# A change to a kernel

A Trainium2 kernel in raw Bass for eight cores. Each change is traced through the code before it is run; then its result is given, and at the end why.

## The inputs

From the reference program:

~~~python
D_MODEL = 1024
BATCH = 8
SEQ = 4096
DEPTH = 1
CHUNK = 64
SUB = 16
N_SUB = CHUNK // SUB
HG_DK = 128
HG_HEADS = D_MODEL // HG_DK
HG_DV = D_MODEL // HG_HEADS
HG_WIDTH = HG_HEADS * HG_DK
HG_VWIDTH = HG_HEADS * HG_DV
CONV_WIDTH = D_MODEL
CONV_TAPS = 31
FFN_HIDDEN = -(-8 * D_MODEL // (3 * 256)) * 256
DEEPNORM_ALPHA = (2 * DEPTH) ** 0.25
DEEPNORM_BETA = (8 * DEPTH) ** -0.25
LN_EPS = 1e-5
IN_WIDTH = 2 * HG_WIDTH + 2 * HG_VWIDTH + 2 * CONV_WIDTH + 2 * D_MODEL
IN_SPLITS = [HG_WIDTH,
             2 * HG_WIDTH,
             2 * HG_WIDTH + HG_VWIDTH,
             2 * HG_WIDTH + 2 * HG_VWIDTH,
             2 * HG_WIDTH + 2 * HG_VWIDTH + CONV_WIDTH,
             2 * HG_WIDTH + 2 * HG_VWIDTH + 2 * CONV_WIDTH,
             2 * HG_WIDTH + 2 * HG_VWIDTH + 2 * CONV_WIDTH + D_MODEL]
kernel_name = "hgrn2_conformer_conv_gated_hybrid"
def setup_inputs(seed: int = 0) -> dict:
    key = jax.random.key(seed)
    ks = jax.random.split(key, 20)
    f32 = jnp.float32
    def nrm(k, shape, scale):
        return jax.random.normal(k, shape, f32) * scale
    return {
        "x": jax.random.normal(ks[0], (BATCH, SEQ, D_MODEL), f32),
        "w_in": nrm(ks[1], (DEPTH, D_MODEL, IN_WIDTH), D_MODEL ** -0.5),
        "lb_param": nrm(ks[2], (DEPTH + 1, HG_WIDTH), 0.1),
        "hg_norm_g": 1.0 + nrm(ks[3], (DEPTH, HG_DV), 0.01),
        "w_hg_out": nrm(ks[4], (DEPTH, HG_VWIDTH, D_MODEL), HG_VWIDTH ** -0.5),
        "conv_w": nrm(ks[5], (DEPTH, CONV_TAPS, CONV_WIDTH), CONV_TAPS ** -0.5),
        "conv_b": nrm(ks[6], (DEPTH, CONV_WIDTH), 0.01),
        "conv_ln_g": 1.0 + nrm(ks[7], (DEPTH, CONV_WIDTH), 0.01),
        "conv_ln_b": nrm(ks[8], (DEPTH, CONV_WIDTH), 0.01),
        "w_conv_out": nrm(ks[9], (DEPTH, CONV_WIDTH, D_MODEL), CONV_WIDTH ** -0.5),
        "w_out": nrm(ks[10], (DEPTH, D_MODEL, D_MODEL), D_MODEL ** -0.5 * DEEPNORM_BETA),
        "ln1_g": 1.0 + nrm(ks[11], (DEPTH, D_MODEL), 0.01),
        "ln1_b": nrm(ks[12], (DEPTH, D_MODEL), 0.01),
        "w_ffn_in": nrm(ks[13], (DEPTH, D_MODEL, 2 * FFN_HIDDEN), D_MODEL ** -0.5),
        "w_ffn_out": nrm(ks[14], (DEPTH, FFN_HIDDEN, D_MODEL), FFN_HIDDEN ** -0.5 * DEEPNORM_BETA),
        "ln2_g": 1.0 + nrm(ks[15], (DEPTH, D_MODEL), 0.01),
        "ln2_b": nrm(ks[16], (DEPTH, D_MODEL), 0.01),
    }
~~~

## The kernel

This version passes the check below. Parts that the changes do not touch are left out, as marked.

~~~python
import numpy as np
from contextlib import ExitStack
import concourse.bass as bass
import concourse.mybir as mybir
from concourse.bass_utils import run_bass_kernel_spmd
F32 = mybir.dt.float32
BF16 = mybir.dt.bfloat16
AF = mybir.ActivationFunctionType
ALU = mybir.AluOpType
D = 1024
NH = 8
FFN = 2816
NFF = FFN // 128
# ... lines 14 to 18 left out
SEQ = 4096
TS = 512
NT = SEQ // TS
NB = SEQ // 128
NSTEP = 4 * NT
TW = 158
CG = 16
UW = 33
# ... lines 27 to 30 left out
KH = NFF // 2
WPROD = ("P1", "P4", "P2", "P6", "P7", "P5", "P3")
NWS = len(WPROD) * KH
# ... lines 34 to 40 left out
NCAST = 21
NCASTS = NCAST + 4
# ... lines 43 to 45 left out
CSTEPS = NSTEP - 4
def conv_plan():
# ... lines 48 to 62 left out
    for g in range(8, CG):
        units.append([("c", 3 * CG + g)])
    lead, rest = units[:4], units[4:]
    steps = []
    for s in range(NSTEP + 1):
        a, b = [min(len(rest), len(rest) * k // CSTEPS) for k in (s, s + 1)]
        mine = rest[a:b]
        where = ("q", "og", "k", "k2", "v") if len(mine) > 4 else ("q", "og", "k", "k2")
        here = {w: [] for w in ("f", "q", "og", "k", "k2", "v")}
        for i, turn in enumerate(mine):
# ... lines 73 to 81 stand in the diff
    return [u for turn in lead for u in turn], steps
class Sbuf:
# ... lines 84 to 88 left out
    def at(self, name, off, shape, dt):
        nb = 4 if dt == F32 else 2
        for d in shape[1:]:
            nb *= d
        assert self.base + off + nb <= self.end, (name, self.base + off + nb - self.end)
        self.n += 1
        return self.nc.alloc_sbuf_tensor_at(f"sb_{name}_{self.n}", shape, dt, offset=self.base + off)
def pages(nbytes):
    return (nbytes + PAGE - 1) // PAGE * PAGE
def build_nc():
    nc = bass.Bass("TRN2", target_bir_lowering=False)
    def din(name, shape):
        return nc.dram_tensor(name, shape, F32, kind="ExternalInput").ap()
# ... lines 102 to 110 left out
    out_d = nc.dram_tensor("out", [SEQ, D], F32, kind="ExternalOutput").ap()
    w2b_d = nc.dram_tensor("w2b", [NW2, 128, 4096], BF16).ap()
    w2f_d = din("w2f", [128, 4 * KH * 512])
    ws_d = nc.dram_tensor("ws", [128, (NWS + KH) * 512], BF16).ap()
    xtb_d = nc.dram_tensor("xtb", [NT, 128, 8, TS], BF16).ap()
# ... lines 116 to 120 left out
    A = Sbuf(nc)
    es = ExitStack()
    with es:
# ... lines 124 to 139 left out
        slots = [A.at(f"W{i}", wo + i * 8192, [128, 8, 512], BF16) for i in range(5)]
        ro = take(65536)
        xT = A.at("xT", ro, [128, NT, 8, TS], BF16)
        uo = take(2 * 256 * UW * 2)
        ub = [A.at(f"u{i}", uo + i * 256 * UW * 2, [128, 64, UW, 4], BF16) for i in range(2)]
        to = take(2 * 5120)
# ... lines 146 to 157 left out
        og = [A.at(f"og{p}", take(2048), [128, 2, TS], BF16) for p in range(2)]
# ... lines 159 to 169 left out
        def sub(start, end):
            c = [start]
            def f(name, shape, dt):
                nb = 4 if dt == F32 else 2
# ... lines 174 to 181 left out
        inU = sub(uo, to)
        inT = sub(to, fo)
        inF = sub(fo, A.end - A.base)
        lnt = inR("lnt", [128, 4, D], F32)
        actb = inR("actb", [128, NFF, TS], BF16)
        R0 = inR("R0", [128, 4, D], F32)
# ... lines 188 to 194 stand in the diff
        un = inU("un", [128, 8, TS], BF16)
        on2o = uo + 24576
        on2 = inU("on2", [128, 8, TS], BF16)
        Hsum = A.at("Hs", on2o, [128, 4, 4, 256], BF16)
        mixed = A.at("mixed", wo + 3 * 8192, [128, 8, TS], BF16)
        scb = [inT(f"b{i}", [128, TS], BF16) for i in range(2)]
        cmean = inT("cmean", [128, TS], F32)
        crstd = inT("crstd", [128, TS], F32)
        scr = [inT(f"q{i}", [128, TS], F32) for i in range(4)]
# ... lines 204 to 209 left out
        stt_ = [inF(f"st{i}", [128, 64], F32) for i in range(4)]
        snap = [scr[0], scr[1], scr[2], inF("s7b", [128, TS], F32)]
        gate12 = inF("g12", [128, 256], F32)
        Rb = [R0, R1]
# ... lines 214 to 218 left out
        def sem(name):
            return es.enter_context(nc.semaphore(name))
        p_f, p_q, p_t, p_a, p_og, p_k, p_o, p_v, p_m = [sem("p_" + n) for n in ("f", "q", "t", "a", "og", "k", "o", "v", "m")]
# ... lines 222 to 259 left out
        def rows2(i):
            return (2, 3, 0, 1) if i else (0, 1, 2, 3)
# ... lines 262 to 265 left out
        def plan_bank(key, who, at=None):
# ... lines 267 to 277 left out
        for sc in SECT:
# ... lines 279 to 326 left out
        def filled(key):
            return PUSE[key][0] + 1
        def emptied(key):
            return (a_p2 if PUSE[key][1] == "a" else d_p2), PUSE[key][2]
# ... lines 331 to 337 left out
        WSEQ, WFINAL = [], []
        for sc in SECT:
# ... lines 340 to 349 left out
            elif sc[0] == "f1":
                for n in range(NPB):
                    WSEQ += [(sc, 10 + n), (sc, 200 + n)]
                    P, k = SUMSEQ[4 * n + 3]
                    WFINAL += [("1P4", i, n), ("1" + P, i, k)]
            elif i == 0:
                WSEQ += [(sc, b) for b in range(21, 27)]
                WFINAL += [("f2", i, 3, k // 3) for k in range(6)]
            else:
# ... lines 359 to 367 stand in the diff
        SLAT, MLAT = {}, {}
        for i in range(1, NT):
            for n in range(NPB + 1):
                for C, back in (("C21", 1), ("C12", 2), ("C22", 1), ("C11", 0)):
                    if 0 <= n - back < NPB:
                        SLAT[C, i, n - back] = len(SLAT) + 1
                for C, back in (("C21", 1), ("C22", 1), ("C11", 0)):
# ... lines 375 to 381 stand in the diff
            up, low = RAWROWS[("B11", "B12")[k]], RAWROWS[("B21", "B22")[k]]
            RAWPARTS[21 + 3 * k] = [(0, up, 8)]
            RAWPARTS[22 + 3 * k] = [(0, up + 8, 3), (3, low, 5)]
# ... lines 385 to 391 stand in the diff
        a_p2, d_p2 = sem("a_p2"), sem("d_p2")
        LNSEQ = [("l1", 0, tb) for tb in range(4)]
        for i in range(1, NT):
            LNSEQ += [("l1", i, tb) for tb in range(4)] + [("l2", i - 1, tb) for tb in rows2(i - 1)]
        LNSEQ += [("l2", NT - 1, tb) for tb in rows2(NT - 1)]
        L2AT = {(i, tb): 4 * i + n for i in range(NT) for n, tb in enumerate(rows2(i))}
        LNAT = {k: n + 1 for n, k in enumerate(LNSEQ)}
        TAIL = {(NSTEP - 3, 0): ("m", 0), (NSTEP - 3, 1): ("m", 1), (NSTEP - 2, 0): ("c", 0), (NSTEP - 2, 1): ("m", 2),
                (NSTEP - 1, 0): ("m", 3), (NSTEP - 1, 1): ("m", 4), (NSTEP, 0): ("m", 5), (NSTEP, 1): ("m", 6),
                (NSTEP, 2): ("m", 7)}
# ... lines 402 to 408 stand in the diff
        m_cp = [sem(f"m_cp{k}") for k in range(4)]
        m_o = [sem(f"m_o{k}") for k in range(2)]
        def h_of(i):
            return xT2 if i == NT - 1 else hT
        def hidden_done(e, i):
            if i == 0:
                e.wait_ge(p_p2, filled(("fu", 0, NFF - 1)))
                e.wait_ge(*emptied(("fu", 0, NFF - 1)))
            else:
                e.wait_ge(p_p2, filled(("1P3", i, NPB - 1)))
                e.wait_ge(*emptied(("1P3", i, NPB - 1)))
                e.wait_ge(d_ml, MLAT["C22", i, NPB - 1])
        def glu_x(q, blk):
            return (blk,) if q < 3 else (2 * (blk % 16), 2 * (blk % 16) + 1)
        def x_here(e, t):
            if t == 0:
                e.wait_ge(a_x0, 8)
            elif t < 3:
                e.wait_ge((d_x1, d_x2)[t - 1], 2)
            else:
                e.wait_ge(m_x[t], 32)
# ... lines 430 to 441 left out
        def tensor_program(e):
# ... lines 443 to 446 left out
            def c_units(units):
                for u in units:
# ... lines 449 to 452 left out
                    if kind == "g":
                        q, blk = divmod(n, NB)
                        W = slots[SLOT1[8 + q]]
# ... lines 456 to 493 left out
            def pair_product(i, P, n):
                key, h = ("1" + P, i, n), h_of(i)
                if P in RAWAT:
                    W = quarter(w_here(WIDX[("f1", i), 10 + n]), RAWAT[P])
                else:
                    g = SUMAT[P, n]
                    W = quarter(w_here(WIDX[("f1", i), 200 + g // 4]), g % 4)
# ... lines 501 to 536 left out
            def tail(s, k):
                what, j = TAIL.get((s, k), ("", 0))
# ... lines 539 to 661 left out
            for sc in SECT[1:]:
                i = sc[1]
                if sc[0] in ("mb", "m"):
                    for j in range(8):
                        n = WIDX[sc, j]
                        W = w_here(n)
# ... lines 668 to 700 left out
                elif sc[0] == "f1":
                    halves = True
                    for jj in range(NFF):
                        if jj % 2 == 0:
                            W = w_here(WIDX[sc, 10 + jj // 2])
# ... lines 706 to 733 left out
                else:
                    for m, P in enumerate(WPROD):
                        for g in range(m * KH // 8, ((m + 1) * KH - 1) // 8 + 1):
                            w_here(WIDX[sc, 100 + g])
                        for q in range(2):
# ... lines 739 to 747 left out
                            for kc in range(KH):
                                r = m * KH + kc
                                W = slots[WSLOT[WIDX[sc, 100 + r // 8]]]
# ... lines 751 to 761 left out
        def scalar_program(e):
# ... lines 763 to 832 left out
            def tail(s, k):
                what, j = TAIL.get((s, k), ("", 0))
# ... lines 835 to 917 left out
            for sc in SECT[1:]:
                i = sc[1]
                if sc[0] in ("mb", "m"):
                    for j in range(8):
                        for k, c in enumerate(branches(sc[0], j)):
                            n = j if sc[0] == "mb" else 2 * j + k
                            key = ("mg", i, j, c)
                            e.wait_ge(p_p2, filled(key))
                            if n >= 4:
                                e.wait_ge(d_mx, 8 * i + (j - 3 if sc[0] == "mb" else j - 1))
                            e.activation(out=scr[n % 4][:], in_=pbank(key), func=AF.Tanh, scale=0.5).then_inc(a_p2, 1)
                        if sc[0] == "mb" and 1 <= j < 5:
                            for jj in (2 * j - 2, 2 * j - 1):
                                e.wait_ge(o_e, 3 * NSTEP)
                                e.wait_ge(d_kb, 2 * NSTEP)
                                conv_square(1, jj, conv_scratch(1, 1, jj))
                        if sc[0] == "mb" and j == 6:
                            conv_mean(1)
                        if sc[0] == "mb" and j == 7:
# ... lines 937 to 981 left out
                elif sc[0] == "f1":
                    nxt = i + 2 < NT
                    for jj in range(NFF):
                        key = ("fg", i, jj)
                        e.wait_ge(p_p2, filled(key))
                        if jj >= 3:
                            e.wait_ge(*emptied(("fu", i, jj - 3)))
# ... lines 989 to 999 left out
                        if nxt and jj >= 18:
# ... lines 1001 to 1007 stand in the diff
                        rows_bf16(i + 1, tb)
        def vector_program(e):
            def c_units(units):
                for kind, n in units:
# ... lines 1012 to 1026 left out
                    elif n % 2 == 1:
# ... lines 1028 to 1030 left out
                        e.tensor_scalar(out=yst[n % 3][:, :, ::-1], in0=ps.rearrange("p (a b) -> p a b", a=4), scalar1=0.5,
                                        scalar2=None, op0=ALU.mult, op1=ALU.bypass).then_inc(d_y, 1)
# ... lines 1033 to 1049 left out
            def row_sums(i):
                h = h_of(i)
                B = lambda k, l: h[:, 4 * k:4 * k + 4, 256 * l:256 * l + 256]
                T1, T2, T3, T4 = [Hsum[:, k] for k in range(4)]
# ... lines 1054 to 1061 left out
            def pair_sums(n):
                k = WIDX[("f1", 0), 10 + n]
                W = slots[WSLOT[k]][:].rearrange("p a b -> p (a b)")
# ... lines 1065 to 1076 left out
            def add_bank(P, i, n):
                of = {"P2": "P1", "P4": "P6", "P5": "P7"}[P]
                key, c = ("1" + P, i, n), snap_of(of, n)
                e.wait_ge(p_p2, filled(key))
                e.wait_ge(*emptied(("1" + of, i, n)))
                e.tensor_tensor(out=c[:], in0=c[:], in1=pbank(key), op=ALU.add).then_inc(d_p2, 1)
            def hidden_sum(C, i, n):
# ... lines 1084 to 1086 left out
                e.tensor_tensor(out=actb[:, j, t:t + 256], in0=c[:, 0:256], in1=c[:, 256:512], op=ALU.mult).then_inc(d_ml, 1)
            def hidden_psum(i, n):
                e.wait_ge(a_sl, SLAT["C12", i, n])
                e.tensor_tensor(out=actb[:, 2 * n, 256:512], in0=gate12[:], in1=pbank(("1P3", i, n))[:, 256:512],
                                op=ALU.mult).then_inc(d_p2, 1)
            def conv_norm(i, j):
                e.wait_ge(a_c, 2 * i + 2)
                e.wait_ge(a_cq, 8 * i + 8)
                e.scalar_tensor_tensor(out=cpre[:, j, :], in0=cpre[:, j, :], scalar=cb[:, j:j + 1], in1=cmean[:],
                                       op0=ALU.add, op1=ALU.subtract).then_inc(d_cn, 1)
                e.wait_ge(d_cn, 2 * (8 * i + j) + 1)
# ... lines 1098 to 1105 stand in the diff
                e.tensor_scalar(out=st[:, 14:15], in0=st[:, 13:14], scalar1=(4.0 if what == "l1" else 1.0) * LN_EPS,
                                scalar2=None, op0=ALU.add, op1=ALU.bypass).then_inc(d_st, 1)
            def row_norm(i, tb):
                n, st, r = LNAT["l1", i, tb], stt_[tb], Rb[i % 2][:, tb, :]
                e.wait_ge(m_lnt, 16)
                e.scalar_tensor_tensor(out=r, in0=r, scalar=st[:, 12:13], in1=lnt[:, 0, :], op0=ALU.subtract,
                                       op1=ALU.mult).then_inc(d_ln, 1)
                e.wait_ge(d_ln, 2 * (4 * i + tb) + 1)
# ... lines 1114 to 1151 stand in the diff
                S = [Ssum[:, k] for k in range(4)]
                for k in which:
                    if k == 0:
                        hidden_done(e, i)
                        if i + 2 < NT:
                            e.wait_ge(a_un, 8 * (i + 3))
# ... lines 1158 to 1162 left out
            def part_out(P, i, q):
                key, R = (P, i, q), Rb[i % 2]
                e.wait_ge(p_p2, filled(key))
# ... lines 1166 to 1170 left out
                def more(tb, nb, prior):
                    r = R[:, tb, nb * 512:(nb + 1) * 512]
                    e.wait_ge(*emptied((prior, i, q)))
# ... lines 1174 to 1190 left out
            def tail(s, k):
                what, j = TAIL.get((s, k), ("", 0))
# ... lines 1193 to 1345 left out
            for sc in SECT[1:]:
# ... lines 1347 to 1373 left out
                elif sc[0] == "op":
# ... lines 1375 to 1377 left out
                    R = Rb[i % 2]
# ... lines 1379 to 1416 left out
                elif sc[0] == "f1":
                    nxt = i + 2
                    for jj in range(NFF):
                        e.wait_ge(*emptied(("fg", i, jj)))
                        e.wait_ge(p_p2, filled(("fu", i, jj)))
                        e.tensor_tensor(out=actb[:, jj, :], in0=scr[jj % 3][:], in1=pbank(("fu", i, jj)),
                                        op=ALU.mult).then_inc(d_p2, 1)
# ... lines 1424 to 1432 left out
                            conv_norm(nxt, 2 * (jj - 16))
                            conv_norm(nxt, 2 * (jj - 16) + 1)
# ... lines 1435 to 1443 stand in the diff
                                e.wait_ge(d_ln, 2 * tb + 2)
# ... lines 1445 to 1452 stand in the diff
                    else:
                        act_sums(i, (0, 1))
                        for P in WPROD:
                            for q in range(2):
# ... lines 1457 to 1459 left out
                                if P == "P4" and q == 1:
                                    act_sums(i, (3,))
                                if i < NT - 1 and P in ("P2", "P6"):
# ... lines 1463 to 1484 stand in the diff
                    if b in (2, 9):
                        e.wait_ge(d_w0, 4)
                    elif b == 3:
                        e.wait_ge(p_g, NB)
                    elif b in (10, 7):
                        e.wait_ge(*{10: (p_v, NT), 7: (p_g, 3 * NB)}[b])
# ... lines 1491 to 1494 left out
                    else:
                        e.wait_ge(p_v, 2 * NT)
                e.dma_start(out=slots[SLOT1[b]][:, 2 * k:2 * k + 2, :].rearrange("p a b -> p (a b)"),
                            in_=w1_d[b, :, k * 1024:(k + 1) * 1024]).then_inc(m_w1[SLOT1[b]], 16)
            def row_rstd(what, i, tb):
                n, st = LNAT[what, i, tb], stt_[tb]
                e.wait_ge(d_st, 4 * n)
                e.tensor_tensor(out=st[:, 15:16], in0=st[:, 14:15], in1=c_mhalf, op=ALU.pow).then_inc(o_pw, 1)
            def row_shift(i, tb):
                st = stt_[tb]
# ... lines 1505 to 1516 stand in the diff
            w1q = [(b, k) for b in (9, 2, 3, 10, 4, 5, 11, 6, 7) for k in range(4)]
            for s in range(NSTEP):
                t = s % NT
                glus = sum(u[0] == "g" for u in CUNITS[:len(LEAD) + sum(len(h[w]) for h in CPLAN[:s] for w in h)])
                while xq and 4 + 2 * (10 - len(xq)) < glus:
# ... lines 1522 to 1527 left out
                    e.dma_start(out=xT[:, t_, 4 * k:4 * k + 4, :], in_=xt_d[t_, :, 4 * k:4 * k + 4, :]).then_inc(m_x[t_], 16)
                if s >= 1:
                    e.wait_ge(a_f, s + 1)
                    for _ in range(2):
                        if w1q and (s // NT, glus // NB) >= (0, 0) and \
                                s >= {10: 8, 4: 8, 11: 16, 6: 16}.get(w1q[0][0], 0) and \
                                glus >= {3: 32, 5: 64, 7: 96}.get(w1q[0][0], 0):
# ... lines 1535 to 1541 stand in the diff
                            e.dma_start(out=w2b_d[b, :, k * 2048:(k + 1) * 2048],
                                        in_=w2_d[b, :, k * 2048:(k + 1) * 2048]).then_inc(m_cw[b >= 9], 16)
                        else:
                            h = KH * 256
                            to = list(RAWROWS.values())[b - NCAST] * 512 + k * h
                            of = (b - NCAST) * 2 * h + k * h
                            e.dma_start(out=ws_d[:, to:to + h], in_=w2f_d[:, of:of + h]).then_inc(m_cf, 16)
                if cz > ca:
# ... lines 1550 to 1560 left out
                e.tensor_copy(out=E[:, :, 1:9:2], in_=F3[:, :, 64:TS:128]).then_inc(o_e, 1)
                e.tensor_copy(out=E[:, :, 2:10:2], in_=F3[:, :, 0:TS:128]).then_inc(o_e, 1)
# ... lines 1563 to 1569 left out
                e.tensor_tensor(out=r[:, :, 0:8:2], in0=E[:, :, 0:8:2], in1=E[:, :, 1:8:2], op=ALU.mult).then_inc(o_r, 1)
                cast(1)
            for sc in SECT[2:]:
                i = sc[1]
                if sc[0] == "op":
                    for tb in range(4):
                        row_rstd("l1", i, tb)
                elif sc[0] == "f1":
                    if i and i + 2 < NT:
# ... lines 1579 to 1589 stand in the diff
                if b >= 100:
                    load_parts(n)
                    return
                c0, c1 = (0, 4096)
                if sc[0] == "f1" and sc[1]:
                    c1 = 3072
                elif sc[0] == "ma":
                    c1 = 2048
                elif sc[0] == "mb":
                    c0 = 2048
                if WPRIOR[n] is not None:
                    slot_free(n)
                if b >= 21:
                    e.wait_ge(m_cf, 16 * 8)
                    for at, row, rows in RAWPARTS[b]:
                        e.dma_start(out=slots[WSLOT[n]][:, at:at + rows, :].rearrange("p a b -> p (a b)"),
                                    in_=ws_d[:, row * 512:(row + rows) * 512]).then_inc(m_w[WSLOT[n]], 16)
# ... lines 1607 to 1620 stand in the diff
                w = slots[WSLOT[n]][:].rearrange("p a b -> p (a b)")
                slot_free(n)
                if WSEQ[n][1] >= 200:
                    g = WSEQ[n][1] - 200
                    for k in range(2):
                        e.wait_ge(m_fs[k], 64 * (6 - k))
                    e.dma_start(out=w, in_=wf_d[:, g * 4096:(g + 1) * 4096]).then_inc(m_w[WSLOT[n]], 16)
# ... lines 1628 to 1635 stand in the diff
                    if q == 0:
                        e.wait_ge(d_fs, 4 * n + 4)
# ... lines 1638 to 1652 stand in the diff
                    e.wait_ge(m_y[k], 16 * sum(G % 3 == k for G in range((q + 1) * CG)))
                e.dma_start(out=cpre[:, 2 * q:2 * q + 2, :], in_=src).then_inc(m_cp[q], 16)
            def load_R(i, tb):
                e.dma_start(out=Rb[i % 2][:, tb, :], in_=x_d[i * TS + tb * 128:i * TS + (tb + 1) * 128, :]).then_inc(m_R[i % 2], 16)
            def load_on(i):
                e.wait_ge(m_os, 16 * (3 * NT + i + 1))
                e.dma_start(out=(on2 if i else on0)[:], in_=ons_d[i]).then_inc(m_on, 16)
            def load_x(i):
                e.wait_ge(m_xs, 16 * (NT - 1))
                e.dma_start(out=xT2[:], in_=xtb_d[i]).then_inc(m_xT2, 16)
# ... lines 1663 to 1678 left out
            def store_rows(i, tb):
                e.wait_ge(o_b, L2AT[i, tb] + 1)
                e.dma_start(out=out_d[i * TS + tb * 128:i * TS + (tb + 1) * 128, :], in_=Rb[i % 2][:, tb, :]).then_inc(
                    m_o[i % 2], 16)
# ... lines 1683 to 1701 left out
            for s in range(NSTEP + 1):
# ... lines 1703 to 1706 left out
                if s == NSTEP - 7:
                    e.wait_ge(p_q, 3 * NT)
                    load_w(0)
                if s == NSTEP - 4:
                    e.wait_ge(p_g, 4 * NB)
                    load_w(1)
                    e.wait_ge(p_v, NSTEP - 4)
                    load_on(0)
                c_units(CPLAN[s]["f"])
# ... lines 1716 to 1724 stand in the diff
                        load_cpre(0, q)
                for w in ("og", "k", "k2", "v"):
# ... lines 1727 to 1739 stand in the diff
                load_cpre(1, q)
            for n0, (sc, b) in enumerate(WSEQ):
# ... lines 1742 to 1757 stand in the diff
                    e.dma_start(out=lnt[:].rearrange("p a b -> p (a b)"), in_=lnp_d).then_inc(m_lnt, 16)
                if sc == ("m", 1):
                    if b == 0:
                        e.wait_ge(p_p2, filled(("c2", 1)))
                        for tb in range(4):
                            load_R(1, tb)
                    if b == 1:
                        e.wait_ge(a_un, 16)
                        for q in range(4):
                            load_cpre(2, q)
                if sc[0] == "f1":
                    if i == 0:
                        store_pair_sums(b - 10)
                    if b in (11, 13, 15, 17) and 1 <= i < NT - 1:
                        e.wait_ge(m_o[(i - 1) % 2], 64 * ((i - 1) // 2 + 1))
# ... lines 1773 to 1775 left out
                if sc[0] == "op" and b == 8 and 1 <= i < NT - 1:
                    if i == 1:
                        e.wait_ge(m_fs[0], 64 * 6)
                    else:
                        e.wait_ge(p_p2, filled(("1P5", i - 1, NPB - 1)))
                    load_on(i + 1)
                    if i == 1:
                        e.wait_ge(m_fs[1], 64 * 5)
# ... lines 1784 to 1792 stand in the diff
                        load_cpre(i + 1, q)
                if sc[0] == "m" and i >= 2 and b in (4, 5, 6, 7):
                    store_rows(i - 2, rows2(i - 2)[b - 4])
# ... lines 1796 to 1810 stand in the diff
            return W[:].rearrange("p a b -> p (a b)")[:, k * 1024:(k + 1) * 1024].rearrange("p (a x c) -> p a x c", a=4, x=2)
# ... lines 1812 to 1815 left out
        def conv_add(e, s1, s2, i, j):
            base = 0 if i == 2 else 7 * (i - 3)
            e.wait_ge(m_cp[j // 2], 16 * (i + 1))
            if j == 1:
                e.wait_ge(d_cn, 16 * i)
            else:
                e.wait_ge(s1, base + j - 1)
            e.tensor_tensor(out=cmean[:], in0=cpre[:, 0, :] if j == 1 else cmean[:], in1=cpre[:, j, :],
                            op=ALU.add).then_inc(s1, 1)
# ... lines 1825 to 1827 left out
            e.tensor_tensor(out=crstd[:], in0=scr[3][:] if j == 1 else crstd[:], in1=scr[3 + j % 3][:],
                            op=ALU.add).then_inc(s2, 1)
# ... lines 1830 to 1865 left out
        w2.append(np.concatenate([h.reshape(8, 128, 256).transpose(1, 0, 2).reshape(128, 2048) for h in halves], axis=1))
    for nb in range(2):
# ... lines 1868 to 1871 left out
        w2.append(np.concatenate([q.transpose(2, 0, 1, 3).reshape(128, 1024) for q in quarters], axis=1))
# ... lines 1873 to 1903 left out
~~~

## The check

Each version is built for the chip and then run in the instruction-level simulator with its race detector on. The run must end, and the outputs must be finite and agree with the reference within bounds. A version can fail by a data race, a semaphore race, a deadlock, NaN or inf, wrong values, a read of memory that it has not written, or a refusal by the build. The simulator fills memory that was never written with NaN and refuses most reads of bytes that still belong to an earlier tile.

## Change 1, to the kernel above

~~~diff
--- before.py
+++ after.py
@@ -73,9 +73,16 @@
             here[where[min(i, len(where) - 1)]] += turn
         steps.append(here)
     last = [units[k][0] for k in range(-8, 0)]
-    for here in steps:
+    for s, here in enumerate(steps):
         for w in here:
             here[w] = [u for u in here[w] if u not in last]
+        convs = [u for w in ("q", "og", "k", "k2", "v") for u in here[w] if u[0] == "c"]
+        spots = {1: ("k2",), 2: ("q", "k2"), 3: ("q", "k2", "v"), 4: ("q", "og", "k2", "v")}.get(len(convs))
+        if spots and s < CSTEPS - 2:
+            for w in ("q", "og", "k", "k2", "v"):
+                here[w] = [u for u in here[w] if u[0] == "g"]
+            for w, u in zip(spots, convs):
+                here[w].append(u)
     for (s, w), u in zip(((CSTEPS - 2, "k"), (CSTEPS - 2, "v"), (CSTEPS - 1, "f"), (CSTEPS - 1, "q"), (CSTEPS - 1, "og"),
                           (CSTEPS - 1, "k"), (CSTEPS - 1, "v"), (CSTEPS, "f")), last):
         steps[s][w].append(u)
@@ -188,7 +195,8 @@
         hT = inR("hT", [128, 8, TS], BF16)
         hso = ro + 16384 + NFF * TS * 2 + 16384
         Ssum = A.at("Ss", hso, [128, 4, KH, 256], BF16)
-        Tsum = [A.at(f"Ts{k}", hso + k * KH * 1024, [128, KH, 512], BF16) for k in range(2)]
+        Tsum = [A.at(f"Ts{k}", hso + k * KH * 1024, [128, KH, 512], BF16) for k in range(2)] + [
+            A.at("Ts2", uo, [128, KH, 512], BF16)]
         part = A.at("part", ro + 8192, [128, 8, TS], F32)
         on0 = A.at("on0", ro + 24576, [128, 8, TS], BF16)
         cpre = inU("cpre", [128, 8, TS], F32)
@@ -359,9 +367,11 @@
                 WSEQ += [(sc, 100 + g) for g in range((NWS + 7) // 8)]
                 WFINAL += [(WPROD[min(8 * g + 7, NWS - 1) // KH], i, 1) for g in range((NWS + 7) // 8)]
         WIDX = {w: n for n, w in enumerate(WSEQ)}
-        WSLOT = ([0, 4] * 4 + [2, 1, 0, 4] * 2 + [5, 6, 2, 1, 0, 4] * 64)[:len(WSEQ)]
-        WPRIOR = [max((k for k in range(n) if WSLOT[k] == WSLOT[n]), default=None) for n in range(len(WSEQ))]
+        WSLOT = ([0, 4] * 4 + [0, 4, 2, 1] * 2 + [5, 6, 2, 1, 0, 4] * 64)[:len(WSEQ)]
+        WPRIOR = [max((k for k in range(8 if 8 <= n < 16 else 0, n) if WSLOT[k] == WSLOT[n]), default=None)
+                  for n in range(len(WSEQ))]
         m_w = {i: sem(f"m_w{i}") for i in (0, 1, 2, 4, 5, 6)}
+        m_wh = {i: sem(f"m_wh{i}") for i in (0, 4)}
         m_wt, m_wu, m_cf, m_xs = [sem(n) for n in ("m_wt", "m_wu", "m_cf", "m_xs")]
         d_tw, d_sw, d_ht, d_fs, d_ml, a_sl = [sem(n) for n in ("d_tw", "d_sw", "d_ht", "d_fs", "d_ml", "a_sl")]
         m_fs = [sem(f"m_fs{k}") for k in range(2)]
@@ -375,7 +385,7 @@
                     if 0 <= n - back < NPB:
                         MLAT[C, i, n - back] = len(MLAT) + 1
             SLAT["C12", i, NPB - 1] = len(SLAT) + 1
-        SUMROWS = [(21, 0, 8, "P6", 0), (22, 0, 3, "P6", 8), (22, 3, 8, "P4", 0), (23, 0, 6, "P4", 5)]
+        SUMROWS = [(22, 3, 8, "P4", 0), (23, 0, 6, "P4", 5)]
         RAWROWS = {"B11": WPROD.index("P1") * KH, "B21": WPROD.index("P2") * KH, "B22": WPROD.index("P3") * KH, "B12": NWS}
         RAWPARTS = {}
         for k in range(2):
@@ -385,7 +395,7 @@
             RAWPARTS[23 + 3 * k] = [(0, low + 5, 6)]
         WARRIVE, come = {}, {}
         for n in range(len(WSEQ)):
-            way = m_w[WSLOT[n]]
+            way = (m_wh if 8 <= n < 16 and WSLOT[n] in m_wh else m_w)[WSLOT[n]]
             come[way.name] = come.get(way.name, 0) + 16 * len(RAWPARTS.get(WSEQ[n][1], (0,)))
             WARRIVE[n] = way, come[way.name]
         p_p2 = sem("p_p2")
@@ -402,7 +412,7 @@
         a_hb, a_ni, a_cq, a_c, a_un = [sem("a_" + n) for n in ("hb", "ni", "cq", "c", "un")]
         d_mx, d_st, d_ln, d_cs, d_cn, d_s1, d_s2, d_b = [
             sem("d_" + n) for n in ("mx", "st", "ln", "cs", "cn", "s1", "s2", "b")]
-        d_m2, d_r = sem("d_m2"), sem("d_r")
+        d_m2, d_r, d_se = sem("d_m2"), sem("d_r"), sem("d_se")
         o_e0, o_pw, o_nb, o_g, o_b, o_s1, o_s2 = [sem("o_" + n) for n in ("e0", "pw", "nb", "g", "b", "s1", "s2")]
         m_on, m_xT2 = sem("m_on"), sem("m_xT2")
         m_R = [sem(f"m_R{k}") for k in range(2)]
@@ -1001,7 +1011,7 @@
                             conv_out(i + 2, 2 * (jj - 18))
                             conv_out(i + 2, 2 * (jj - 18) + 1)
                 elif i == NT - 1:
-                    for tb in rows2(i)[:3]:
+                    for tb in rows2(i)[:2]:
                         rows_scaled(i, tb)
                 else:
                     for tb in range(4 if i == NT - 2 else 2):
@@ -1098,8 +1108,12 @@
                 e.tensor_tensor(out=cpre[:, j, :], in0=cpre[:, j, :], in1=crstd[:], op=ALU.mult).then_inc(d_cn, 1)
             def row_stats(what, i, tb):
                 n, st, R = LNAT[what, i, tb], stt_[tb], Rb[i % 2]
-                for q in range(2):
-                    e.bn_stats(out=st[:, q * 6:q * 6 + 6], in_=R[:, tb, q * 512:(q + 1) * 512]).then_inc(d_st, 1)
+                if (what, i) == ("l2", NT - 1):
+                    e.wait_ge(d_se, 4)
+                    e.bn_stats(out=st[:, 6:12], in_=R[:, tb, 512:1024]).then_inc(d_st, 2)
+                else:
+                    for q in range(2):
+                        e.bn_stats(out=st[:, q * 6:q * 6 + 6], in_=R[:, tb, q * 512:(q + 1) * 512]).then_inc(d_st, 1)
                 e.wait_ge(d_st, 4 * n - 2)
                 e.bn_aggr(out=st[:, 12:14], in_=st[:, 0:12]).then_inc(d_st, 1)
                 e.wait_ge(d_st, 4 * n - 1)
@@ -1114,38 +1128,49 @@
                 e.wait_ge(o_pw, n)
                 e.scalar_tensor_tensor(out=r, in0=r, scalar=st[:, 15:16], in1=lnt[:, 1, :], op0=ALU.mult,
                                        op1=ALU.add).then_inc(d_ln, 1)
+            def rows_centred(tb):
+                r = Rb[1][:, tb, :]
+                e.wait_ge(d_st, 4 * LNAT["l2", NT - 1, tb])
+                e.scalar_tensor_tensor(out=r, in0=r, scalar=stt_[tb][:, 12:13], in1=lnt[:, 2, :], op0=ALU.subtract,
+                                       op1=ALU.mult).then_inc(d_r, 1)
+            def rows_spread(tb, c):
+                r = Rb[1][:, tb, c]
+                e.wait_ge(o_pw, LNAT["l2", NT - 1, tb])
+                e.scalar_tensor_tensor(out=r, in0=r, scalar=stt_[tb][:, 15:16], in1=lnt[:, 3, c], op0=ALU.mult,
+                                       op1=ALU.add).then_inc(d_r, 1)
             def rows_back(i, tb):
                 key = ("ht", i, tb)
                 e.wait_ge(p_p2, filled(key))
                 if i == 1 and tb == 0:
-                    e.wait_ge(m_wu, 32)
+                    e.wait_ge(m_wu, 48)
                 e.tensor_copy(out=h_of(i)[:, :, tb * 128:(tb + 1) * 128],
                               in_=pbank(key).bitcast(BF16).rearrange("p (a b) -> p a b", b=128)).then_inc(d_p2, 1)
-            def weight_sums():
-                Wb = {b: slots[WSLOT[WIDX[("f2", 0), b]]] for b in range(21, 27)}
-                for b in range(21, 27):
-                    e.wait_ge(*WARRIVE[WIDX[("f2", 0), b]])
-                hidden_done(e, 0)
-                e.wait_ge(a_un, 24)
-                def upper(n, a, b):
-                    return Wb[21 + 3 * n + a // 8][:, a % 8:a % 8 + b - a, :]
-                def lower(n, a, b):
-                    return upper(n, KH + a, KH + b)
-                T3, T1 = Tsum
-                for a, b in ((0, 5), (5, 8), (8, 11)):
-                    inst = e.tensor_tensor(out=T3[:, a:b, :], in0=lower(1, a, b), in1=upper(1, a, b), op=ALU.subtract)
-                inst.then_inc(d_tw, 1)
-                for a, b in ((0, 8), (8, 11)):
-                    inst = e.tensor_tensor(out=T1[:, a:b, :], in0=upper(1, a, b), in1=upper(0, a, b), op=ALU.subtract)
-                inst.then_inc(d_tw, 1)
-                e.wait_ge(d_tw, 2)
-                e.wait_ge(p_p2, filled(("f2", 0, 3, 0)))
-                for a, b in ((0, 8), (8, 11)):
-                    inst = e.tensor_tensor(out=upper(0, a, b), in0=T3[:, a:b, :], in1=upper(0, a, b), op=ALU.add)
-                inst.then_inc(d_tw, 1)
-                e.wait_ge(d_tw, 3)
-                for a, b in ((0, 5), (5, 8), (8, 11)):
-                    inst = e.tensor_tensor(out=lower(0, a, b), in0=lower(0, a, b), in1=upper(0, a, b), op=ALU.subtract)
+            Wb = {b: slots[WSLOT[WIDX[("f2", 0), b]]] for b in range(21, 27)}
+            def upper(n, a, b):
+                return Wb[21 + 3 * n + a // 8][:, a % 8:a % 8 + b - a, :]
+            def lower(n, a, b):
+                return upper(n, KH + a, KH + b)
+            def weight_sum(k):
+                T3, T1, T2 = Tsum
+                if k == 0:
+                    for b in range(21, 27):
+                        e.wait_ge(*WARRIVE[WIDX[("f2", 0), b]])
+                    hidden_done(e, 0)
+                    for a, b in ((0, 5), (5, 8), (8, 11)):
+                        inst = e.tensor_tensor(out=T3[:, a:b, :], in0=lower(1, a, b), in1=upper(1, a, b), op=ALU.subtract)
+                elif k == 1:
+                    for a, b in ((0, 8), (8, 11)):
+                        inst = e.tensor_tensor(out=T1[:, a:b, :], in0=upper(1, a, b), in1=upper(0, a, b), op=ALU.subtract)
+                elif k == 2:
+                    e.wait_ge(d_tw, 1)
+                    e.wait_ge(a_un, 24)
+                    for a, b in ((0, 8), (8, 11)):
+                        inst = e.tensor_tensor(out=T2[:, a:b, :], in0=T3[:, a:b, :], in1=upper(0, a, b), op=ALU.add)
+                else:
+                    e.wait_ge(d_tw, 3)
+                    e.wait_ge(p_p2, filled(("f2", 0, 3, 0)))
+                    for a, b in ((0, 5), (5, 8), (8, 11)):
+                        inst = e.tensor_tensor(out=lower(0, a, b), in0=lower(0, a, b), in1=T2[:, a:b, :], op=ALU.subtract)
                 inst.then_inc(d_tw, 1)
             def act_sums(i, which):
                 a = lambda k, l: actb[:, KH * k:KH * (k + 1), 256 * l:256 * (l + 1)]
@@ -1435,9 +1460,9 @@
                 else:
                     R = Rb[i % 2]
                     if i == 0:
+                        weight_sum(0)
+                        weight_sum(1)
                         for nb in range(2):
-                            if nb == 1:
-                                weight_sums()
                             for tb in range(4):
                                 key, r = ("f2", i, tb, nb), R[:, tb, nb * 512:(nb + 1) * 512]
                                 e.wait_ge(p_p2, filled(key))
@@ -1445,8 +1470,12 @@
                                 e.wait_ge(a_hb, tb + 1)
                                 e.scalar_tensor_tensor(out=r, in0=r, scalar=ALPHA, in1=pbank(key), op0=ALU.mult,
                                                        op1=ALU.add).then_inc(d_p2, 1)
-                                if nb == 0:
-                                    row_norm(1, tb)
+                                if nb == 0 and tb == 0:
+                                    weight_sum(2)
+                                if (nb, tb) in ((0, 1), (0, 2), (1, 0), (1, 1)):
+                                    row_norm(1, 2 * nb + tb - (not nb))
+                                if nb == 0 and tb == 3:
+                                    weight_sum(3)
                                 if nb == 1:
                                     e.wait_ge(*emptied(key))
                                     row_stats("l2", i, tb)
@@ -1463,22 +1492,28 @@
                                     row_norm(i + 1, q + 2 * (P == "P6"))
                                 if i == NT - 2 and P in ("P5", "P3"):
                                     rows_back(NT - 1, q + 2 * (P == "P3"))
+                                if i == NT - 1 and P in ("P2", "P7"):
+                                    tb = q + 2 * (P == "P7")
+                                    e.wait_ge(*emptied((P, i, q)))
+                                    e.bn_stats(out=stt_[tb][:, 0:6], in_=R[:, tb, 0:512]).then_inc(d_se, 1)
                                 if P in ("P5", "P3"):
                                     e.wait_ge(*emptied((P, i, q)))
                                     row_stats("l2", i, q + 2 * (P == "P5"))
+                                if i == NT - 1 and (P, q) == ("P3", 0):
+                                    rows_centred(0)
                     if sc == ("f2", NT - 1):
-                        tb = rows2(i)[3]
-                        st = stt_[tb]
+                        r3 = R[:, 3, :]
+                        e.wait_ge(d_r, 1)
+                        rows_spread(0, slice(0, D))
+                        rows_centred(1)
+                        e.wait_ge(d_r, 3)
                         for h in range(2):
-                            c = slice(h * 512, (h + 1) * 512)
-                            e.scalar_tensor_tensor(out=R[:, tb, c], in0=R[:, tb, c], scalar=st[:, 12:13], in1=lnt[:, 2, c],
-                                                   op0=ALU.subtract, op1=ALU.mult).then_inc(d_r, 1)
-                        for h in range(2):
-                            c = slice(h * 512, (h + 1) * 512)
-                            e.wait_ge(o_pw, LNAT["l2", i, tb])
-                            e.wait_ge(d_r, h + 1)
-                            e.scalar_tensor_tensor(out=R[:, tb, c], in0=R[:, tb, c], scalar=st[:, 15:16], in1=lnt[:, 3, c],
-                                                   op0=ALU.mult, op1=ALU.add).then_inc(d_r, 1)
+                            rows_spread(1, slice(h * 512, h * 512 + 512))
+                        c = slice(512, D)
+                        e.wait_ge(a_ni, L2AT[i, 3] + 1)
+                        e.tensor_tensor(out=r3[:, c], in0=r3[:, c], in1=lnt[:, 2, c], op=ALU.mult).then_inc(d_r, 1)
+                        e.wait_ge(d_r, 6)
+                        e.tensor_tensor(out=r3[:, c], in0=r3[:, c], in1=lnt[:, 3, c], op=ALU.add).then_inc(d_r, 1)
         def gpsimd_program(e):
             def w1_chunk(b, k):
                 if k == 0:
@@ -1505,12 +1540,14 @@
                 e.wait_ge(o_pw, LNAT["l2", i, tb])
                 e.tensor_scalar(out=st[:, 16:17], in0=st[:, 12:13], scalar1=st[:, 15:16], scalar2=-1.0, op0=ALU.mult,
                                 op1=ALU.mult).then_inc(o_nb, 1)
-            def row_affine(i, tb):
-                n, r = L2AT[i, tb] + 1, Rb[i % 2][:, tb, :]
+            def row_scale(i, tb, c):
+                n, r = L2AT[i, tb] + 1, Rb[i % 2][:, tb, c]
                 e.wait_ge(a_ni, n)
-                e.tensor_tensor(out=r, in0=r, in1=lnt[:, 2, :], op=ALU.mult).then_inc(o_g, 1)
+                e.tensor_tensor(out=r, in0=r, in1=lnt[:, 2, c], op=ALU.mult).then_inc(o_g, 1)
+            def row_offset(i, tb, c):
+                n, r = L2AT[i, tb] + 1, Rb[i % 2][:, tb, c]
                 e.wait_ge(o_g, n)
-                e.tensor_tensor(out=r, in0=r, in1=lnt[:, 3, :], op=ALU.add).then_inc(o_b, 1)
+                e.tensor_tensor(out=r, in0=r, in1=lnt[:, 3, c], op=ALU.add).then_inc(o_b, 1)
             e.wait_ge(d_gu, 3)
             e.dma_start(out=identB[:], in_=id_d).then_inc(m_id, 16)
             xq = [(t, k) for t in range(3, NT) for k in range(2)]
@@ -1535,7 +1572,7 @@
                             w1_chunk(*w1q.pop(0))
                 if s == 1:
                     e.dma_start(out=tabb_d, in_=tab_d).then_inc(m_tab, 16)
-                ca, cz = [max(0, min(NCASTS, (k * NCASTS) // (NSTEP - 6))) for k in (s - 2, s - 1)]
+                ca, cz = [max(0, min(NCASTS, (k * NCASTS) // (NSTEP - 11))) for k in (s - 2, s - 1)]
                 def cast(k):
                     for b in range(ca, cz):
                         if b < NCAST:
@@ -1579,11 +1616,23 @@
                         for j in range(1, 8):
                             conv_add(e, o_s1, o_s2, i + 2, j)
                 elif sc[0] == "f2":
-                    for tb in rows2(i):
-                        row_rstd("l2", i, tb)
-                        if (i, tb) != (NT - 1, rows2(i)[3]):
+                    whole = slice(0, D)
+                    if i == NT - 1:
+                        for tb in (2, 3):
+                            row_rstd("l2", i, tb)
                             row_shift(i, tb)
-                            row_affine(i, tb)
+                        row_scale(i, 2, whole)
+                        row_rstd("l2", i, 0)
+                        row_rstd("l2", i, 1)
+                        row_offset(i, 2, whole)
+                        row_scale(i, 3, slice(0, 512))
+                        row_offset(i, 3, slice(0, 512))
+                    else:
+                        for tb in rows2(i):
+                            row_rstd("l2", i, tb)
+                            row_shift(i, tb)
+                            row_scale(i, tb, whole)
+                            row_offset(i, tb, whole)
         def sync_program(e):
             def load_w(n):
                 sc, b = WSEQ[n]
@@ -1607,14 +1656,14 @@
                     return
                 e.wait_ge(m_cw[b >= 9], 16 * (18 if b < 9 else 24))
                 e.dma_start(out=slots[WSLOT[n]][:].rearrange("p a b -> p (a b)")[:, c0:c1],
-                            in_=w2b_d[b, :, c0:c1]).then_inc(m_w[WSLOT[n]], 16)
+                            in_=w2b_d[b, :, c0:c1]).then_inc(WARRIVE[n][0], 16)
             def slot_free(n):
                 e.wait_ge(p_p2, filled(WFINAL[WPRIOR[n]]))
                 if WSEQ[WPRIOR[n]][0] == ("f2", 0):
-                    if WSEQ[WPRIOR[n]][1] < 24:
-                        e.wait_ge(m_wt, 64)
+                    if WSEQ[WPRIOR[n]][1] in (22, 23):
+                        e.wait_ge(m_wt, 32)
                     else:
-                        e.wait_ge(d_tw, 2)
+                        e.wait_ge(d_tw, 3)
                 if WSEQ[WPRIOR[n]][0] == ("f1", 0):
                     e.wait_ge(d_fs, 4 * (WSEQ[WPRIOR[n]][1] - 9))
             def load_parts(n):
@@ -1628,8 +1677,8 @@
                 else:
                     g = WSEQ[n][1] - 100
                     cols = min(8, NWS - 8 * g) * 512
-                    e.wait_ge(m_wt, 64)
-                    e.wait_ge(m_wu, 32)
+                    e.wait_ge(m_wt, 32)
+                    e.wait_ge(m_wu, 48)
                     e.dma_start(out=w[:, 0:cols], in_=ws_d[:, g * 4096:g * 4096 + cols]).then_inc(m_w[WSLOT[n]], 16)
             def store_pair_sums(n):
                 for q, P in enumerate(("P5", "P6", "P7", "P3")):
@@ -1638,15 +1687,17 @@
                     g = SUMAT[P, n]
                     e.dma_start(out=wf_d[:, g * 1024:(g + 1) * 1024], in_=Fst[n % 2][:, q]).then_inc(m_fs[n % 2], 16)
             def store_sums():
+                for k, P in enumerate(("P7", "P5", "P6")):
+                    r = WPROD.index(P) * KH
+                    e.wait_ge(d_tw, k + 1)
+                    e.dma_start(out=ws_d[:, r * 512:(r + KH) * 512],
+                                in_=Tsum[k][:].rearrange("p a b -> p (a b)")).then_inc(m_wu, 16)
+            def store_in_place():
                 e.wait_ge(d_tw, 4)
                 for b, a, z, P, r in SUMROWS:
                     r += WPROD.index(P) * KH
                     e.dma_start(out=ws_d[:, r * 512:(r + z - a) * 512],
                                 in_=slots[WSLOT[WIDX[("f2", 0), b]]][:, a:z, :].rearrange("p a b -> p (a b)")).then_inc(m_wt, 16)
-                for k, P in enumerate(("P7", "P5")):
-                    r = WPROD.index(P) * KH
-                    e.dma_start(out=ws_d[:, r * 512:(r + KH) * 512],
-                                in_=Tsum[k][:].rearrange("p a b -> p (a b)")).then_inc(m_wu, 16)
             def load_cpre(i, q):
                 src = bass.AP(ys_h, 2 * q * 128 * SEQ + i * TS, [[SEQ, 128], [128 * SEQ, 2], [1, TS]])
                 for k in range(3):
@@ -1716,9 +1767,9 @@
                 c_units(CPLAN[s]["q"])
                 if s >= 2:
                     store_on(s - 2)
-                if 11 <= s < 10 + NT:
-                    x_here(e, s - 10)
-                    e.dma_start(out=xtb_d[s - 10], in_=xT[:, s - 10]).then_inc(m_xs, 16)
+                if 8 <= s < 7 + NT:
+                    x_here(e, s - 7)
+                    e.dma_start(out=xtb_d[s - 7], in_=xT[:, s - 7]).then_inc(m_xs, 16)
                 if s == NSTEP - 4:
                     e.wait_ge(p_c, 4 * CG)
                     for q in range(4):
@@ -1727,13 +1778,20 @@
                     c_units(CPLAN[s][w])
                 for k in range(3):
                     what, j = TAIL.get((s, k), ("", 0))
-                    if what == "m":
-                        load_w(j + 2 if j < 6 else j + 4)
+                    if what == "m" and j < 6:
+                        load_w(j + 2)
+                if s == NSTEP - 2:
+                    load_w(8)
+                    load_w(9)
                 if s == NSTEP - 1:
+                    load_on(1)
+                    e.wait_ge(p_v, NSTEP - 1)
+                    for tb in range(4):
+                        load_R(0, tb)
                     e.wait_ge(p_q, NSTEP)
-                    load_w(8)
+                    load_w(10)
                     e.wait_ge(p_v, NSTEP)
-                    load_w(9)
+                    load_w(11)
             store_on(NSTEP - 1)
             for q in range(4):
                 e.wait_ge(a_un, 2 * q + 2)
@@ -1742,16 +1800,12 @@
                 i = sc[1]
                 if n0 < 8:
                     continue
-                if sc[0] == "mb" and b == 0:
+                if sc[0] == "mb" and b == 4:
                     e.wait_ge(p_o, NSTEP)
                     e.wait_ge(d_ot, NSTEP)
                     load_w(16)
                     load_w(17)
-                if sc[0] == "mb" and b == 4:
-                    for tb in range(4):
-                        load_R(0, tb)
                 if sc[0] == "mb" and b == 6:
-                    load_on(1)
                     load_x(1)
                 if sc == ("op", 0) and b == 8:
                     e.wait_ge(d_mx, 8)
@@ -1784,9 +1838,11 @@
                     load_x(i + 1)
                 if sc == ("f2", 0) and b == 21:
                     store_sums()
+                if sc == ("f2", 0) and b == 22:
+                    store_in_place()
                 if sc[0] == "m" and i >= 2 and i + 1 < NT and b == 1:
                     if i == 2:
-                        e.wait_ge(m_wu, 32)
+                        e.wait_ge(m_wu, 48)
                     else:
                         e.wait_ge(p_p2, filled(("P3", i - 2, 1)))
                     for q in range(4):
@@ -1796,15 +1852,13 @@
                 for n in range(n0 + 1, len(WSEQ)):
                     if WPRIOR[n] == n0:
                         load_w(n)
-            for tb in rows2(NT - 1)[:3]:
-                store_rows(NT - 1, tb)
-            tb = rows2(NT - 1)[3]
-            for h in range(2):
-                c = slice(h * 512, (h + 1) * 512)
-                e.wait_ge(d_r, 3 + h)
-                e.dma_start(out=out_d[(NT - 1) * TS + tb * 128:(NT - 1) * TS + (tb + 1) * 128, c], in_=Rb[1][:, tb, c]).then_inc(m_o[1], 16)
+            for tb, c0, c1, way, n in ((0, 0, D, d_r, 2), (2, 0, D, o_b, L2AT[NT - 1, 2] + 1), (1, 0, 512, d_r, 4),
+                                       (1, 512, D, d_r, 5), (3, 0, 512, o_b, L2AT[NT - 1, 3] + 1), (3, 512, D, d_r, 7)):
+                row = (NT - 1) * TS + tb * 128
+                e.wait_ge(way, n)
+                e.dma_start(out=out_d[row:row + 128, c0:c1], in_=Rb[1][:, tb, c0:c1]).then_inc(m_o[1], 16)
             for k in range(2):
-                e.wait_ge(m_o[k], 64 * (NT // 2) + 16 * k)
+                e.wait_ge(m_o[k], 64 * (NT // 2) + 32 * k)
         def snap_of(P, n):
             return {"P1": snap[0], "P6": snap[1]}[P] if P != "P7" else snap[2 + n % 2]
         def quarter(W, k):
~~~

### Trace

1. The hunks in order:
- Plan: for s < CSTEPS-2, conv units move to spots among q/og/k/k2/v.
- Buffers: new `Ts2`, [128, KH, 512] bf16 at `uo`.
- WSLOT, WPRIOR, new `m_wh`: weight loads 8..15 use slots 0, 4, 2, 1.
- SUMROWS: only the P4 pieces remain. WARRIVE selects `m_wh`.
- New sem `d_se`. Scalar's last chunk scales two row blocks, not three.
- `row_stats`: the last l2 uses one bn_stats with +2. New `rows_centred`, `rows_spread`. `m_wu` threshold 32 to 48.
- `weight_sums` is split into `weight_sum(0..3)`, with its calls and `row_norm(1,·)` moved.
- Last tail: row blocks divided over vector, gpsimd and scalar. Cast divisor becomes NSTEP-11.
- Sync: `m_wt` 64 to 32, `store_sums` / `store_in_place`, xtb store, `load_R(0)` and `load_on(1)` earlier, final stores.

2. Conv plan. Does any spot list have the wrong length? Sizes 1 to 4 map to 1, 2, 3 and 4 spots. With 5 or more, `spots` is None and the placement stays. If convs is empty, `get(0)` is None. The conv units keep their order across sections, and there are as many spots as conv units, so no unit is lost.

3. Weight loads 8..15. Load 8 goes to slot 0 with WPRIOR None (`range(8, 8)` is empty), while load 4 (slot 0) may still be in use. `load_w` gives "ma" `c1 = 2048` and "mb" `c0 = 2048`, so loads 0..7 fill columns 0..2047 and loads 8..15 fill 2048..4095. The halves are disjoint. Arrivals: `way` is `m_wh` for 8, 9, 12, 13, giving 16, 16, 32, 32, and the DMA increments `WARRIVE[n][0]`, the same sem. Load 12 has prior 8 in the same half. From n = 16 the prior is again taken over everything: n = 20 in slot 0 has prior 12, n = 21 in slot 4 has 13. Closed.

4. Last-chunk statistics. WPROD is P1, P4, P2, P6, P7, P5, P3. The early bn_stats run at P2 (tb 0, 1) and P7 (tb 2, 3): four `d_se` increments before the first `row_stats`, at P5, waits for 4. `d_st` goes 4(n-1) + 2 = 4n-2, then 4n-1, then 4n, matching the unchanged waits. The column half 0 is final at P2 or P7 if the sum follows the Winograd order; the body of `part_out` is left out.

5. Last tail `d_r`: rows_centred(0) gives 1, rows_spread(0) 2, rows_centred(1) 3, the two halves 4 and 5, then r3 multiply 6 and add 7. The stores wait for 2, 4, 5 and 7. Gpsimd's row_scale(2), offset(2), scale(3), offset(3) make `o_g` and `o_b` advance in the order of L2AT (rows2(7) = 2, 3, 0, 1). m_o[1]: four earlier chunks' worth, counting six final stores as 64 + 32, gives 64*4 + 32. m_o[0] is only stored four chunks, 256 in all, if even chunks store through it. The final wait is `64 * (NT // 2) + 32 * k`, so k = 0 needs 256 and k = 1 needs 288. Closed.

6. `row_norm(1,·)`: (0,1)→0, (0,2)→1, (1,0)→2, (1,1)→3. The order is unchanged for `d_ln`. `row_stats("l2", 0, tb)` writes `stt_[tb]` at (1, tb), after row_norm(1, tb) in each case. Closed.

7. Where do the three Tsum buffers lie? KH = 11, so each takes 11*512*2 = 11264 bytes.
- `hso = ro + 16384 + 22*512*2 + 16384` = ro + 55296.
- Ts0 = ro+55296 .. ro+66560. Ts1 = ro+66560 .. ro+77824.
- `ro = take(65536)` is followed directly by `uo = take(...)`, and `sub(uo, to)`, `sub(to, fo)` treat these as ascending neighbours. So uo = ro + 65536, taking `take` as a plain bump; its body is left out. The passing code supports this: it waits `a_un` 24 (cpre of chunk 2 consumed) before writing Ts0/Ts1, and sync waits `m_wu` ahead of the `load_cpre(i + 1, q)` calls at i == 2. Both are needed only if these buffers reach into `cpre` at uo. `act_sums` also waits `a_un` for Ssum at the same hso.
- In terms of uo: Ts0's last 1024 bytes are uo..uo+1024, which is T3[:, 10, :]. Ts1 is uo+1024..uo+12288.
- Ts2 is uo..uo+11264. It covers the last row of Ts0 and ten of the eleven rows of Ts1.

8. Is dropping `a_un` 24 from weight_sum(0) and (1) itself a race? They reach cpre bytes 0..12288, which is j = 0..5. Scalar's conv_out(2, j) for j = 4, 5 is at jj = 20, before its activation of ("fg", 0, 21). Vector waits emptied of that key in its own loop, and ScalarE is strict FIFO. j = 6, 7 start at 12288. That removal closes.

9. Who still needs Ts0 and Ts1 when Ts2 is written? Readers, in sync's `store_sums`:
`e.wait_ge(d_tw, k + 1)` then `e.dma_start(out=ws_d[...], in_=Tsum[k][:]...).then_inc(m_wu, 16)`.
Ts0 is read after d_tw 1, Ts1 after d_tw 2. The writer, in weight_sum(2):
`e.wait_ge(d_tw, 1)`, `e.wait_ge(a_un, 24)`, then `out=T2[:, a:b, :]` for (0,8) and (8,11).
Between weight_sum(1) and this stand only the ("f2",0,0,0) bank wait, `a_hb` and the scalar_tensor_tensor. None of these waits for `m_wu`. The DMAs have just been issued when vector writes T2. Could a_un or p_p2 imply that the stores finished? a_un 24 comes from scalar in f1, and p_p2 from tensor matmuls of f2 that need actb and the raw weights, not the rows of `ws` that `store_sums` writes. No printed wait connects them. `e.wait_ge(m_wu, 48)` stands only in rows_back, in load_parts and ahead of the `load_cpre(i + 1, q)` calls at i == 2, all later, and 48 cannot come before the third store. Hence the DMA read of Ts1 (and of the tail of Ts0) and the vector write of Ts2 touch the same bytes with nothing ordering them: a race in every schedule.

10. Values too: the first instruction of weight_sum(2) writes T2[:, 0:8], which replaces T3[:, 10], and the second computes T2[:, 10] from that T3[:, 10]. There is no wait between them either. The Trainium skill's VectorE page warns that a same-engine read after a write is not made safe by the DRAIN. So P6's row 10, and P4's through weight_sum(3), are wrong even with the stores finished, and P5 in `ws` may be mixed with P6.

11. Remaining. The slot release for b = 21 moves to d_tw 3, and the readers of upper(0) in b 21 and 22 end there; b 22 and 23 wait m_wt 32, two stores. No deadlock is seen: weight_sum(3) waits for a bank that vector has already passed. `load_R(0)` at NSTEP-1 waits p_v NSTEP-1, with tiles 4..6 of xT beneath R0 (38912 to 55296, each tile 8192); tile 6 is last used at step NSTEP-2. The xtb stores of those tiles began by step 13, and the printed lines hold no `m_xs` wait before it. That is possible trouble, less certain.

12. Ranking: the Ts2 overlap comes first, an unordered vector write against the DMA reads of Ts1 and Ts0 that the race detector is expected to report. Wrong values from T3[:, 10] would follow. The m_xs matter is only possible. The forecast is a data race.

Verdict before the run: it fails with a data race (chance of passing: 5 in 100).

### Result

The version failed with a data race.

~~~text
RaceCondition: Single-core race (core 0)
WRITE(sb_Ts2_57_99) without proper synchronization with prior op READ(sb_Ts0_55_97) that updates m_wu to 16, but this WRITE only waited on m_wu >= 0. The prior op is SDMA packets on HWDGE queue of SP (qSPDynamicHW) engines 0,1,2,3,4,5,6,7,8,9,10,11,12,13,14,15 (#305 on engine 0).
Prior Instruction I-31946 :  SP DMACopy out=[dt.bfloat16@ws_set+22528:[[45056, 128], [1, 5632]]] in=[dt.bfloat16@sb_Ts0_55_97_set:[[5632, 128], [1, 5632]]] queue=qSPDynamicHW mode=Copy oob_is_err=True cce_op=AluOpType.bypass single_packet=False ant_dge_precooked=True  update:S[m_wu]+=16
Current Instruction I-26996 : DVE TensorTensor out=[dt.bfloat16@sb_Ts2_57_99_set:[[5632, 128], [1, 4096]]] in=[dt.bfloat16@sb_Ts0_55_97_set:[[5632, 128], [1, 4096]], dt.bfloat16@sb_W4_12_54_set:[[4096, 128], [1, 4096]]] op=AluOpType.add 
~~~

## Trying a fix

Steps 7, 9 and 10 hold the fault. READ(sb_Ts0) is the `P7` store, whose count is `m_wu` 16. The `sb_Ts2` WRITE over [1, 4096], rows 0 to 8, waited for `m_wu` >= 0. A repair needs Ts2 clear of T3's row 10, plus a wait for both stores.

~~~diff
--- before.py
+++ after.py
@@ -197,5 +197,5 @@
         Ssum = A.at("Ss", hso, [128, 4, KH, 256], BF16)
         Tsum = [A.at(f"Ts{k}", hso + k * KH * 1024, [128, KH, 512], BF16) for k in range(2)] + [
-            A.at("Ts2", uo, [128, KH, 512], BF16)]
+            A.at("Ts2", hso + KH * 1024, [128, KH, 512], BF16)]
         part = A.at("part", ro + 8192, [128, 8, TS], F32)
         on0 = A.at("on0", ro + 24576, [128, 8, TS], BF16)
@@ -1164,4 +1164,5 @@
                 elif k == 2:
                     e.wait_ge(d_tw, 1)
+                    e.wait_ge(m_wu, 32)
                     e.wait_ge(a_un, 24)
                     for a, b in ((0, 8), (8, 11)):
~~~

Ts2 now takes exactly Ts1's bytes, and T1 is dead once its store has finished. T3 stays whole. `m_wu` 32 needs both first stores; the third is issued after `d_tw` 3, hence after this wait. `store_sums` issues two stores before it asks for `d_tw` 3, so no cycle appears, provided sync reaches it first. The load of b 26 suggests so. The untested last tail and left-out bodies are the main remaining risk. Chance of passing: 82 in 100.

The patched version passed the check.

The run confirms that the race is gone and that the count of 48 is reached; the patched version was not run on a chip. It cures the fault. Vector no longer overlaps the sum into `Ts2` with the first two stores. The try's sentence on what a repair needs is too strict: `Ts2` could stay at `uo` with the same wait, with the piece (8, 11) taken before (0, 8) and with a wait or an explicit drain between the two pieces, and a place clear of both `Ts0` and `Ts1` would need no wait for their stores. The forecast's order in sync was a guess at left-out lines. Neither hunk was tested alone.

## Why change 1 failed

The rule is from the DMA skill page: only the completion semaphore's full count shows a DMA done. Before the change, T3 + `upper(0)` was written in place, so vector did not overwrite `Ts0` or `Ts1` during their stores. A chip could store P6 bytes as P7 or P5, so the harm is real there too (not run).

The trace in hindsight. The forecast was right. Step 9 decided it, on the overlap computed in step 7, which rested on a guess about the left-out `take`; the message bears out that `Ts2` and `Ts0` overlap. One slip, in step 5: "four earlier chunks' worth". Odd chunks before the last are 1, 3 and 5, so three: 3 * 64 + 6 * 16 = 288, which still equals the wait. Another slip, in step 9: its list of what stands before `weight_sum(2)` leaves out `e.wait_ge(d_ln, 2 * tb + 2)`, a count that vector itself raises in `row_norm`; it does not wait for the stores, so the verdict stands. The second fault, in step 10, `T3[:, 10]` overwritten by the first piece of `weight_sum(2)`, was not shown by a run, and the patched version lacks it because `Ts2` no longer touches `Ts0`. The `m_xs` doubt of step 11 rested on left-out lines; the patched version leaves `load_R(0)` where it was, and the simulator raised nothing there.

To carry over. When a change places a new buffer at a raw offset, add up the byte ranges of every alias around it, and for each overlapped buffer check that the new write is ordered, directly or through other waits, after the last use of the shared bytes. Where that use is a DMA read, a wait for the DMA's full completion count gives that order.
